# A change to a kernel

A Trainium2 kernel in raw Bass. Each change is traced through the code before it is run; then its result is given, and at the end why.

## The inputs

From the reference program:

~~~python
D_MODEL = 1024
BATCH = 1
SEQ = 1024
DEPTH = 1
BRANCH_WIDTH = D_MODEL // 2
HEAD_DIM = 64
N_BRANCH = 4
CONV_WIDTH_A = BRANCH_WIDTH
CONV_K = 3
NSA_HEADS = BRANCH_WIDTH // HEAD_DIM
NSA_KV_GROUPS = 2
NSA_REP = NSA_HEADS // NSA_KV_GROUPS
NSA_WIDTH = NSA_HEADS * HEAD_DIM
KV_WIDTH = NSA_KV_GROUPS * HEAD_DIM
CMP_BLOCK = 32
CMP_STRIDE = 16
SLC_BLOCK = 64
SLC_TOPN = 16
WIN = 512
Q_BLOCK = 128
NEG = -1e30
FORCE = 1e6
POOL_WINDOWS = (2, 4, 8, 16)
POOL_GROUPS = len(POOL_WINDOWS)
POOL_GROUP_DIM = BRANCH_WIDTH // POOL_GROUPS
POOL_WIDTH = BRANCH_WIDTH
SGU_CHUNK = 128
SGU_GROUPS = 4
SGU_WIDTH = BRANCH_WIDTH
SGU_GROUP_DIM = SGU_WIDTH // SGU_GROUPS
D_FF = 2816
FF_CONV_K = 3
RMS_EPS = 1e-6
IN_SPLITS = (CONV_WIDTH_A, CONV_WIDTH_A, CONV_WIDTH_A, NSA_WIDTH, 6 * KV_WIDTH, 3 * NSA_HEADS,
             POOL_WIDTH, 2 * SGU_WIDTH, N_BRANCH * D_MODEL)
N_IN = sum(IN_SPLITS)
kernel_name = 'hybrid_gated_parallel_mixer'
_drawn_inputs = setup_inputs
def setup_inputs(seed: int = 0) -> dict:
    key = jax.random.key(seed)
    k = jax.random.split(key, 20)
    f32 = jnp.float32
    nrm = lambda kk, shape: jax.random.normal(kk, shape, f32)
    L = DEPTH
    return {
        'x': nrm(k[0], (BATCH, SEQ, D_MODEL)),
        'norm1_g': 1.0 + 0.1 * nrm(k[1], (L, D_MODEL)),
        'w_in': nrm(k[2], (L, D_MODEL, N_IN)) * D_MODEL ** -0.5,
        'conv_a_w': nrm(k[3], (L, CONV_K, CONV_WIDTH_A)) * CONV_K ** -0.5,
        'qk_norm_g': 1.0 + 0.1 * nrm(k[4], (L, 4, HEAD_DIM)),
        'cmp_pe': 0.5 * nrm(k[5], (L, 2, CMP_BLOCK, HEAD_DIM)),
        'cmp_w1': nrm(k[6], (L, 2, CMP_BLOCK * HEAD_DIM, HEAD_DIM)) * (CMP_BLOCK * HEAD_DIM) ** -0.5,
        'cmp_w2': nrm(k[7], (L, 2, HEAD_DIM, HEAD_DIM)) * HEAD_DIM ** -0.5,
        'pool_w': nrm(k[8], (L, POOL_GROUPS, POOL_GROUP_DIM, POOL_GROUP_DIM)) * POOL_GROUP_DIM ** -0.5,
        'pool_scale': 1.0 + 0.1 * nrm(k[9], (L, POOL_WIDTH)),
        'sgu_norm_g': 1.0 + 0.1 * nrm(k[10], (L, SGU_WIDTH)),
        'sgu_w': nrm(k[11], (L, SGU_GROUPS, SGU_CHUNK, SGU_CHUNK)) * SGU_CHUNK ** -0.5,
        'sgu_b': 1.0 + 0.1 * nrm(k[12], (L, SGU_GROUPS, SGU_CHUNK)),
        'w_branch': nrm(k[13], (L, N_BRANCH, BRANCH_WIDTH, D_MODEL)) * BRANCH_WIDTH ** -0.5,
        'w_o': nrm(k[14], (L, D_MODEL, D_MODEL)) * D_MODEL ** -0.5,
        'norm2_g': 1.0 + 0.1 * nrm(k[15], (L, D_MODEL)),
        'w_up': nrm(k[16], (L, D_MODEL, 2 * D_FF)) * D_MODEL ** -0.5,
        'conv_ff_w': nrm(k[17], (L, FF_CONV_K, D_FF)) * FF_CONV_K ** -0.5,
        'w_down': nrm(k[18], (L, D_FF, D_MODEL)) * D_FF ** -0.5,
    }
def setup_inputs(seed=0):
    import zlib
    import numpy as np
    out = dict(_drawn_inputs(seed))
    spreads = {}
    factors = {'qk_norm_g': 8.0, 'sgu_norm_g': 2.76}
    for name, (base, spread) in spreads.items():
        noise = np.random.default_rng([zlib.crc32(name.encode()), seed]).standard_normal(out[name].shape)
        drawn = base * np.exp(spread * noise) if base else spread * noise
        out[name] = __import__('jax').numpy.asarray(drawn.astype(out[name].dtype))
    for name, factor in factors.items():
        out[name] = (out[name] * factor).astype(out[name].dtype)
    return out
~~~

## The kernel

This version passes the check below. Parts that the changes do not touch are left out, as marked.

~~~python
from contextlib import ExitStack
import numpy as np
import concourse.bass as bass
from concourse import mybir
ALU = mybir.AluOpType
ACT = mybir.ActivationFunctionType
F32 = mybir.dt.float32
F32R = mybir.dt.float32r
BF16 = mybir.dt.bfloat16
AX = mybir.AxisListType.X
P = 128
S = 1024
DM = 1024
BW = 512
HD = 64
GROUPS = 2
REP = 4
CMP_STRIDE = 16
CMP_BLOCK = 32
# ... lines 20 to 24 left out
TT = S // P
KT = DM // P
BK = BW // P
FT = D_FF // P
HALF = 512
NCMP = (S - CMP_BLOCK) // CMP_STRIDE + 1
CW = NCMP + 1
L16 = CMP_BLOCK // 2
# ... lines 33 to 39 left out
QW = REP * HD
GW = 3 * REP
PW = QW + 6 * HD + GW
SPLITS = 7
SPLIT_ORDER = (6, 0, 2, 3, 1, 4, 5)
# ... lines 45 to 47 left out
POOL_SPLITS = (4, 5)
SPLIT_DMAS = {c: 2 if 2 <= c < 6 else 1 for c in SPLIT_ORDER}
C_CA = 0
C_CF = C_CA + 3 * BK
C_PS = C_CF + 3 * FT
CHAN = C_PS + BK
DMA_SCRATCH = 2048
SBUF_BASE = 16512
SBUF_LOW = (DMA_SCRATCH - 16384) / 1024
KB = 1024
# ... lines 58 to 60 left out
class Chain:
    def __init__(self, eng, sem):
        self.eng, self.sem, self.n, self.base, self.at = eng, sem, 0, 0, 0
    def enter(self, i, per_turn):
        self.base, self.at, self.per_turn = i * per_turn, self.n, per_turn
# ... lines 66 to 73 left out
    def link(self, ins):
        self.mark(ins)
        self.wait()
STAGES = (("merge1", 16, 16), ("conv", 12, 12), ("merge0", 16, 16), ("v", 4, 0), ("pool", 4, 4), ("merge2", 16, 16),
          ("u", 4, 4), ("merge3", 16, 16), ("wo", 8, 0), ("ff", 0, 0))
PIECE = {name: sum(n for _, n, _ in STAGES[:i]) for i, (name, _, _) in enumerate(STAGES)}
CHUNK = {name: sum(n for _, _, n in STAGES[:i]) for i, (name, _, _) in enumerate(STAGES)}
# ... lines 81 to 99 stand in the diff
            tasks.append((i, "cmp", 0, CW, 1, g))
    return tasks
# ... lines 102 to 113 left out
def attention_slots(tasks):
# ... lines 115 to 117 left out
    last_unit = [first_unit[n] + tasks[n][4] - 1 for n in range(len(tasks))]
    slots, at = [], EARLY
    early = [(p,) + pieces[p] for p in range(EARLY)]
    for u in range(len(units) + LAG + 4):
        slot = dict(n=u, pieces=[], unit=None, values=None, turn=None, sum=None, final=None, evacuate=None)
# ... lines 123 to 143 left out
def build(nc, x, norm1_g, w_in, conv_a_w, qk_norm_g, cmp_pe, cmp_w1, cmp_w2, pool_w, pool_scale,
          sgu_norm_g, sgu_w, sgu_b, w_branch, w_o, norm2_g, w_up, conv_ff_w, w_down, out):
    tasks = attention_tasks()
    early, slots, last_unit, UNITS, PIECES = attention_slots(tasks)
# ... lines 148 to 155 left out
    with ExitStack() as ctx:
        def place(name, at_kb, shape, dt):
            return nc.alloc_sbuf_tensor_at(name, shape, dt, offset=SBUF_BASE + int(at_kb * KB))
        def sem(name):
            return ctx.enter_context(nc.semaphore(name))
# ... lines 161 to 167 left out
        w1 = place("w1", 72, [P, 2, L16, HD], F32)
# ... lines 169 to 171 left out
        wp_h = place("wp_h", 104, [P, KT, PW], F32R)
        wp_l = place("wp_l", 104 + KT * PW * 4 / KB, [P, KT, PW], F32R)
# ... lines 174 to 185 left out
        xn = place("xn", SBUF_LOW, [P, 2, DM], F32)
        norm1_b = place("norm1_b", SBUF_LOW + 8, [P, DM], F32)
        proj = place("proj", 186.125, [P, 2, PW], F32)
# ... lines 189 to 195 stand in the diff
        ring_h = place("ring_h", 104, [P, 2, 1024], F32R)
        ring_l = place("ring_l", 112, [P, 2, 1024], F32R)
# ... lines 198 to 252 left out
        def small(name, shape, dt=F32):
            n = int(np.prod(shape[1:])) * (2 if dt == BF16 else 4)
            t = place(name, cur[0], shape, dt)
            cur[0] += -(-n // 32) * 32 / KB
            assert cur[0] <= 207.8, cur[0]
            return t
        ident = small("ident", [P, P])
        identb = small("identb", [P, P], BF16)
        tri = small("tri", [P, P], BF16)
        wstart = small("wstart", [P, P], BF16)
        cmask = small("cmask", [P, TT, CW], BF16)
# ... lines 264 to 270 stand in the diff
        qa = small("qa", [P, 6])
        qr = small("qr", [P, 6])
        qy = small("qy", [P, 6])
        qt = small("qt", [P, 6])
# ... lines 275 to 290 stand in the diff
        const_loaded = sem("const_loaded")
        const2_loaded = sem("const2_loaded")
        w1_loaded = sem("w1_loaded")
        chan_turned = sem("chan_turned")
        chan_done = sem("chan_done")
# ... lines 296 to 300 left out
        xT_done = sem("xT_done")
# ... lines 302 to 309 left out
        wp_loaded = [sem(f"wp_loaded{c}") for c in range(SPLITS)]
        wph_pool = sem("wph_pool")
        wpl_pool = sem("wpl_pool")
        wph_done = sem("wph_done")
        wpl_done = sem("wpl_done")
        proj_done = sem("proj_done")
# ... lines 316 to 318 left out
        qn_done = sem("qn_done")
        qkh_done = sem("qkh_done")
        qkl_done = sem("qkl_done")
# ... lines 322 to 329 stand in the diff
        glog_done = sem("glog_done")
        gate_done = sem("gate_done")
# ... lines 332 to 335 left out
        s_done = sem("s_done")
# ... lines 337 to 414 left out
        dve_chain = sem("dve_chain")
        w_in_k = w_in[0].rearrange("(k p) n -> p k n", p=P)
        def wp_piece(t, c):
            if c < 2:
                return t[:, 4 * c:4 * c + 4, 0:QW]
            if c < 6:
                return t[:, 2 * (c - 2):2 * (c - 2) + 2, QW:QW + 6 * HD]
            return t[:, :, QW + 6 * HD:PW]
        def raw_piece(g, c):
            if c < 2:
                return raw[:, c, 0:4 * QW].rearrange("p (k n) -> p k n", k=4)
            if c < 6:
                return kv_raw[g][:, c - 2, :].rearrange("p (k n) -> p k n", k=2)
            return graw[:, :, :]
# ... lines 429 to 439 left out
        def turned_heads(T):
            return (2, 6, 7, P) if T == LAST else (4, 5, 6, 0)
# ... lines 442 to 448 stand in the diff
            b = first_bank + 2 * (t % 2)
# ... lines 450 to 465 left out
        def _(sp):
            def load_x(t):
                sp.dma_start(x_in[:, t, :], x[0, t * P:(t + 1) * P, :]).then_inc(x_loaded[t], 16)
            def projection_weights(g, c):
                if c < 2:
                    sp.dma_start(raw_piece(g, c), w_in_k[:, 4 * c:4 * c + 4,
                            COL_Q + g * QW:COL_Q + (g + 1) * QW]).then_inc(wp_loaded[c], 16)
                elif c < 6:
                    for k in range(2):
                        sp.dma_start(kv_columns(g, c, k), kv_source(g, c, k)).then_inc(wp_loaded[c], 16)
                else:
                    sp.dma_start(graw[:, :, :], w_in_k[:, :,
                            COL_GATE + g * GW:COL_GATE + (g + 1) * GW]).then_inc(wp_loaded[c], 16)
# ... lines 479 to 486 left out
            load_x(2)
# ... lines 488 to 496 stand in the diff
            sp.wait_ge(sq_done, JUNK)
            load_x(TT - 1)
            sp.wait_ge(xn_done, 4)
            for j in range(2):
                for half in range(2):
                    rows = cmp_w1[0, j, half * L16 * HD:(half + 1) * L16 * HD, :]
                    sp.dma_start(w1[half * HD:(half + 1) * HD, j, :, :],
                                  rows.rearrange("(l d) e -> d l e", d=HD)).then_inc(w1_loaded, 16)
            sp.wait_ge(wpl_done, SPLITS - len(POOL_SPLITS))
# ... lines 506 to 512 stand in the diff
                sp.dma_start(dst, src).then_inc(piece_loaded[slot], 16)
            def ring_piece(slot, k=KT):
                return raw[:, slot, 0:k * P].rearrange("p (k n) -> p k n", k=k)
            def load_merge(b, turn, m0):
# ... lines 517 to 519 left out
                for a in range(2):
                    load(turn * 4 + (m0 + 2 * a), 0, ring_piece(0), w_in_k[:, :, bass.ds(g0[a], P)])
# ... lines 522 to 528 stand in the diff
                col = (BW, 2 * BW, 0)[c % 3] + (c // 3) * P
# ... lines 530 to 590 left out
        def _(pool):
            nc.gpsimd.memset(ident[:, :], 0.0).then_inc(consts_made, 1)
# ... lines 593 to 604 left out
            nc.gpsimd.affine_select(out=cmask[:, :, :], in_=cmask[:, :, :], compare_op=ALU.is_ge, fill=NEG,
                                    base=1 - CMP_BLOCK, pattern=[[P, TT], [-CMP_STRIDE, CW]],
                                    channel_multiplier=1).then_inc(consts_made, 1)
            nc.gpsimd.affine_select(out=any31[:, :], in_=any31[:, :], compare_op=ALU.is_ge, fill=0.0,
# ... lines 609 to 624 stand in the diff
                    pool.wait_ge(both_done, both_at[n] + 1)
                if n >= MAXIMA:
                    pool.wait_ge(s_done, last_unit[n - MAXIMA] + 1)
# ... lines 628 to 630 left out
            pool.wait_ge(proj_done, NTILES)
            make_shift(0)
            for slot in slots:
# ... lines 634 to 639 stand in the diff
                    o = [o_gated[:, (3 * i + b) % 4, :] for b in range(3)]
                    nc.gpsimd.tensor_tensor(o[0], o[0], o[1], ALU.add).then_inc(pool_chain, 1)
                    pool.wait_ge(pool_chain, i + 1)
                    nc.gpsimd.tensor_tensor(o[0], o[0], o[2], ALU.add).then_inc(summed, 1)
            pool.wait_ge(ol_done, NTILES)
# ... lines 645 to 670 left out
            with pool.Fori(0, SEVENS) as t:
# ... lines 672 to 676 left out
                nc.gpsimd.tensor_tensor(s1, raw_block[2], raw_block[3], ALU.add).then_inc(side_done, 1)
# ... lines 678 to 684 left out
        def _(act):
# ... lines 686 to 699 left out
            def high_x(t, half):
                act.wait_ge(xT_done if half else xT_first, t + 1)
                nc.scalar.activation(actT_h[:, 4 * half:4 * half + 4, t * P:(t + 1) * P], x_half(t, half),
                                     ACT.Copy).then_inc(xh_done if half else xh_first, 1)
            def high_weights(g, c):
                act.wait_ge(wp_loaded[c], (g + 1) * 16 * SPLIT_DMAS[c])
                if g:
                    act.wait_ge(*((wp_half, 1) if c in (0, 2, 3) else (proj_done, TT)))
                nc.scalar.activation(wp_piece(wp_h, c), raw_piece(g, c), ACT.Copy).then_inc(wph_done, 1)
# ... lines 709 to 723 left out
            def evacuate_transposes(T):
                g, t = divmod(T, TT)
                act.wait_ge(qkT_done, T + 1)
# ... lines 727 to 733 left out
                nc.scalar.activation(kcT[0:HD, :, t * P:(t + 1) * P], kc[0:HD, :, :], ACT.Copy)
# ... lines 735 to 746 stand in the diff
                nc.scalar.activation(xa[0:NCMP, 0, 1:2], xa[0:NCMP, 0, 0:1], ACT.Sqrt).then_inc(compress_act, 1)
            def compressed_keys(g, step):
                act.wait_ge(compress_pe, step)
                nc.scalar.activation(kcAB[g][:, :, 0:NCMP], bank[:, compress_bank(g), 384:384 + 2 * CW].rearrange(
                    "p (a n) -> p a n", a=2)[:, :, 0:NCMP], ACT.Copy).then_inc(compress_act, 1)
# ... lines 752 to 757 stand in the diff
            def heads_root(T):
                act.wait_ge(qa_done, T + 1)
                nc.scalar.activation(qr[:, :], qa[:, :], ACT.Sqrt).then_inc(qr_done, 1)
            def high_heads(T):
                g, t = divmod(T, TT)
                after(act, qkT_done, 0, T - 1)
                act.wait_ge(qn_done, T + 1)
                d = dup[:, T % 2, :, :]
                nc.scalar.activation(d[:, 0:REP, 0:HD].bitcast(F32R), qkn[:, 0:REP, :], ACT.Copy)
                kd = d[:, 4:8, :].rearrange("p (t a) (u d) -> p t a u d", a=2, u=2)
                for ty in range(2):
# ... lines 769 to 820 stand in the diff
                    nr = CW if tasks[n][1] == "cmp" else P
                    act.wait_ge(s_done, u + 1)
# ... lines 823 to 826 left out
                    nc.scalar.activation(pT_h[0:nr, u % RING, :], pT[0:nr, u % RING, :], ACT.Copy).then_inc(pth_done, 1)
                if slot["evacuate"] is not None:
                    n = slot["evacuate"]
                    act.wait_ge(pv_done, last_unit[n] + 1)
                    after(act, turned, 0, n - 1)
                    nc.scalar.activation(oT[:, n % 2, :], bank[0:HD + 1, 5 + n % 2, :], ACT.Copy).then_inc(evac_done, 1)
# ... lines 833 to 839 stand in the diff
            def high(m, slot, dst, src):
                act.wait_ge(piece_loaded[slot], (m // 2) * 16 + 16 if isinstance(m, int) else m)
                nc.scalar.activation(dst, src, ACT.Copy).then_inc(ph_done, 1)
            def high_ring(turn, per, m, c, slot, k=KT):
                act.wait_ge(piece_loaded[slot], turn * (per // 2 * 16) + (m // 2 * 16 + 16))
                act.wait_ge(mm_done, turn * per + (c + 1))
                nc.scalar.activation(ring_h[:, slot, 0:k * P], raw[:, slot, 0:k * P], ACT.Copy).then_inc(ph_done, 1)
            def merge(b, turn, m0, c0, t0, last=False, beside=None, beside_at=0):
                sig = sig_0 if b == 0 else sig_all
                for a in range(2):
                    for p in (2 * a, 2 * a + 1):
# ... lines 851 to 853 left out
                        if p == 2 * a:
# ... lines 855 to 858 left out
                            nc.scalar.activation(sig[:, a, :], flat[:, p * 1024:(p + 1) * 1024],
                                    ACT.Sigmoid).then_inc(sig_done, 1)
# ... lines 861 to 863 left out
            for c in range(3 * BK):
# ... lines 865 to 867 left out
                if c % 3 == 0:
# ... lines 869 to 871 left out
                    nc.scalar.activation(conv_c[:, q % 2, :], flat[:, (ck_ % 4) * 1024:(ck_ % 4 + 1) * 1024],
                            ACT.Copy).then_inc(convc_done, 1)
                if c % 3 == 2:
                    act.wait_ge(freed, 4 + ck_ + 1)
                    nc.scalar.activation(outb_h[:, q, :], conv_o[:, q % 2, :], ACT.Copy).then_inc(obh_done, 1)
# ... lines 877 to 1081 left out
        def _(dve):
            ch = Chain(dve, dve_chain)
# ... lines 1084 to 1099 left out
            def value_ones(g, zero):
                for a, one in ((v_h[g], 1.0), (v_l[g], 0.0)):
                    ch.link(nc.vector.tensor_scalar(a[:, :, :, HD:HD + 1],
                                                    zero[:, 0:2 * TT].rearrange("p (a t) -> p a t", a=2).unsqueeze(3),
                                                    0.0, one, ALU.mult, ALU.add))
# ... lines 1105 to 1123 left out
            def low_weights(g, c):
                order = SECOND_ORDER if g else SPLIT_ORDER
                dve.wait_ge(wph_done, g * (SPLITS - len(POOL_SPLITS)) + order.index(c) + 1)
                nc.vector.tensor_tensor(wp_piece(wp_l, c), raw_piece(g, c), wp_piece(wp_h, c).bitcast(F32),
                                        ALU.subtract).then_inc(wpl_done, 1)
# ... lines 1129 to 1159 left out
            def heads_inverse(T):
                inverse_root(qa[:, :], qr[:, :], qy[:, :], qt[:, :], 6, qr_done, T + 1)
            def evacuate_keys(T):
                g, t = divmod(T, TT)
                dve.wait_ge(qkT_done, T + 1)
                nc.vector.tensor_copy(kAB[g][:, :, t * P:(t + 1) * P],
                                      bank[:, turned_heads(T)[1], :].rearrange("p (a n) -> p a n", a=4)).then_inc(evk_done, 1)
            def heads_normed(T):
                pr = proj[:, T % 2, :]
                q = pr[:, 0:QW].rearrange("p (r d) -> p r d", d=HD)
                k = pr[:, QW:QW + 6 * HD].rearrange("p (t d) -> p t d", d=HD)[:, 2:6:2, :]
                nc.vector.tensor_tensor(qkn[:, 0:4, :], q, qy[:, 0:4].unsqueeze(2).broadcast_to([P, 4, HD]),
                        ALU.mult)
                ch.link(nc.vector.tensor_tensor(qkn[:, 4:6, :], k,
                        qy[:, 4:6].unsqueeze(2).broadcast_to([P, 2, HD]), ALU.mult))
                nc.vector.tensor_tensor(qkn[:, 0:4, :], qkn[:, 0:4, :],
                        gains[:, 0:1, :].broadcast_to([P, 4, HD]), ALU.mult)
                nc.vector.tensor_tensor(qkn[:, 4:6, :], qkn[:, 4:6, :], gains[:, 2:4, :],
                        ALU.mult).then_inc(qn_done, 1)
            def low_heads(T):
# ... lines 1180 to 1189 left out
                nc.vector.tensor_tensor(v_l[g][:, :, t, 0:HD], kv[:, 3:6:2, :], v_h[g][:, :, t, 0:HD].bitcast(F32),
                                        ALU.subtract).then_inc(qkl_done, 1)
            def row_maximum(at, n, r0, heads, c, w):
# ... lines 1193 to 1196 left out
                                        AX, ALU.max, negate=True).then_inc(max_done, 1)
                if at + 1 == piece_end[n] and n in wide:
# ... lines 1199 to 1204 stand in the diff
                    dve.wait_ge(const2_loaded, 16)
                    ch.link(nc.vector.tensor_scalar(gains[:, 0, :], gains[:, 0, :], HD ** -0.5, None, ALU.mult))
# ... lines 1207 to 1211 left out
                if T + 2 < TT:
                    low_x(T + 2, 0)
# ... lines 1214 to 1241 stand in the diff
                dve.wait_ge(compress_pe, step)
                b = compress_bank(g)
# ... lines 1244 to 1249 left out
                nc.vector.tensor_scalar(xa[0:NCMP, 0, 0:1], xa[0:NCMP, 0, 3:4], 1.0 / HD, EPS, ALU.mult,
                        ALU.add).then_inc(compress_dve, 1)
            def compressed_norm(g, rooted, step=0):
                inverse_root(xa[0:NCMP, 0, 0:1], xa[0:NCMP, 0, 1:2], xa[0:NCMP, 0, 2:3], xa[0:NCMP, 0, 3:4], 1, compress_act, rooted)
                ch.link(nc.vector.tensor_scalar(ck[0:NCMP, :], ck[0:NCMP, :], xa[0:NCMP, 0, 2:3], None, ALU.mult))
                ch.link(nc.vector.tensor_tensor(ck[0:NCMP, :], ck[0:NCMP, :], gains[0:NCMP, 1, :], ALU.mult))
                if step:
                    dve.wait_ge(compress_pe, step)
                twice = ck[0:NCMP, :].unsqueeze(1).broadcast_to([NCMP, 2, HD])
                ch.link(nc.vector.tensor_copy(ckd[0:NCMP, 0, :, :].bitcast(F32R), twice))
# ... lines 1260 to 1273 stand in the diff
                nc.vector.tensor_tensor(pT_l[0:nr, u % RING, :], pT[0:nr, u % RING, :],
                                        pT_h[0:nr, u % RING, :].bitcast(F32), ALU.subtract).then_inc(ptl_done, 1)
            last = None
            for slot in slots:
                for piece in slot["pieces"]:
                    row_maximum(*piece)
# ... lines 1280 to 1294 stand in the diff
                    if n == 0:
                        dve.wait_ge(gate_done, 1)
# ... lines 1297 to 1306 left out
                    nc.vector.tensor_tensor(o_gated[:, n % 4, :].rearrange("p (r d) -> p r d", r=REP), o[:, :, 0:HD],
                                            wgt[:, :].unsqueeze(2).broadcast_to([P, REP,
                                                    HD]), ALU.mult).then_inc(gated, 1)
# ... lines 1310 to 1316 stand in the diff
            def low(turn, per, m, dst, src, hi):
                dve.wait_ge(ph_done, turn * per + (m + 1))
                nc.vector.tensor_tensor(dst, src, hi.bitcast(F32), ALU.subtract).then_inc(pl_done, 1)
# ... lines 1320 to 1322 left out
            def merge(b, turn, m0, c0, t0, last=False, beside=None, beside_at=0):
                sig = sig_0 if b == 0 else sig_all
                for a in range(2):
# ... lines 1326 to 1339 left out
                    else:
                        nc.vector.tensor_tensor(dst, dst, sig[:, a, :], ALU.add).then_inc(acc_done, 1)
# ... lines 1342 to 1595 left out
            def seven(u, last=False):
# ... lines 1597 to 1630 left out
                nc.vector.tensor_tensor(ffd[:, :], ffd[:, :], bank[:, 1, :], ALU.add).then_inc(other_done, 1)
# ... lines 1632 to 1653 left out
        def _(pe):
            pe.wait_ge(consts_made, 12)
            def turn_x(t, half):
# ... lines 1657 to 1665 left out
                ins.then_inc(xT_done if half else xT_first, 1)
            for t in range(2):
                for half in range(2):
# ... lines 1669 to 1674 stand in the diff
                    pe.wait_ge(chan_done, 1)
# ... lines 1676 to 1679 left out
                ins.then_inc(qkT_done, 1)
# ... lines 1681 to 1701 left out
            def rows(at, n, r0, heads, c, w):
# ... lines 1703 to 1706 left out
                else:
                    b = at % 2
                    after(pe, max_done, 0, max(at - 1, EARLY))
                    if at < EARLY + 2:
                        pe.wait_ge(pcopy_done, LAST)
# ... lines 1712 to 1726 left out
            for T in range(NTILES):
# ... lines 1728 to 1732 left out
                for k in range(KT):
                    if T >= 2 and k == 2:
# ... lines 1735 to 1751 stand in the diff
                    nc.tensor.matmul(B, xh, wp_h[:, k, QW:PW], start=first, stop=False)
                    nc.tensor.matmul(A, xh, wp_l[:, k, 0:QW], start=False, stop=False)
                    nc.tensor.matmul(B, xh, wp_l[:, k, QW:PW], start=False, stop=False)
                    nc.tensor.matmul(A, xl, wp_h[:, k, 0:QW], start=False, stop=last)
                    ins = nc.tensor.matmul(B, xl, wp_h[:, k, QW:PW], start=False, stop=last)
                    if T == TT - 1 and k == 3:
# ... lines 1758 to 1780 stand in the diff
            transposes(LAST - 1)
            def scores(u, n, j):
# ... lines 1783 to 1801 left out
                nc.tensor.matmul(o, ones[:, 0:nr], shift[:, n % MAXIMA, :, :], start=False,
                        stop=True).then_inc(s_done, 1)
            def values(u, n, j):
# ... lines 1805 to 1813 left out
                o = bank[0:HD + 1, 5 + n % 2, :]
# ... lines 1815 to 1826 stand in the diff
                if slot["n"] == KEYS_0 + 2:
                    pe.wait_ge(compress_act, 3)
                if slot["n"] == HEADS_LAST:
                    transposes(LAST)
# ... lines 1831 to 1844 stand in the diff
                if slot["n"] == 0:
                    pe.wait_ge(pcopy_done, NTILES)
# ... lines 1847 to 1867 left out
            pe.wait_ge(ol_done, NTILES)
# ... lines 1869 to 2106 left out
~~~

## The check

Each version is built for the chip and then run in the instruction-level simulator with its race detector on. The run must end, and the outputs must be finite and agree with the reference within bounds. A version can fail by a data race, a semaphore race, a deadlock, NaN or inf, wrong values, a read of memory that it has not written, or a refusal by the build. The simulator fills memory that was never written with NaN and refuses most reads of bytes that still belong to an earlier tile.

## Change 1, to the kernel above

~~~diff
--- before.py
+++ after.py
@@ -81,19 +81,19 @@
 def after(eng, semaphore, base, n):
     if n > 0:
         eng.wait_ge(semaphore, base + n)
-TILE_ORDER = list(range(TT - 1, -1, -1))
+TILE_ORDER = [list(range(TT - 1, -1, -1)), list(range(TT))]
 NTILES = GROUPS * TT
 EARLY = 8
-EARLY_TILE = NTILES - 1 - EARLY // 2
+EARLY_TILE = NTILES - EARLY // 2
 LAST = NTILES - 1
-KEYS_0 = 2
-HEADS_LAST = 5
-COMPRESS_FILL = {6: (0, 1), 7: (2, 3)}
-SECOND_1, VALUES_1, ROOT_1, KEYS_1 = 9, 10, 12, 14
+KEYS_0 = 3
+HIGH_LAST, HEADS_LAST = 4, 6
+COMPRESS_FILL = {7: (0,), 8: (1,), 9: (2,), 10: (3,)}
+SILU_1, SECOND_1, VALUES_1, ROOT_1, KEYS_1 = 11, 12, 12, 14, 16
 def attention_tasks():
     tasks = []
     for g in range(GROUPS):
-        for i in TILE_ORDER:
+        for i in TILE_ORDER[g]:
             first = max(0, i - WIN // P)
             tasks.append((i, "slc", 0, (i + 1) * P, i + 1, g))
             tasks.append((i, "win", first * P, (i + 1 - first) * P, i + 1 - first, g))
@@ -189,7 +189,8 @@
         dup = place("dup", 191.25, [P, 2, 10, P], F32)
         qkn = place("qkn", 201.25, [P, 6, HD], F32)
         ones = place("ones", 186.25, [P, P], F32R)
-        h1 = [place(f"h1{g}", SBUF_LOW + 12.125 + 0.5 * g, [HD, 2, CW], F32) for g in range(GROUPS)]
+        h1 = [place(f"h1{g}", at, [HD, 2, CW], F32) for g, at in enumerate((SBUF_LOW + 12.125, 197.5))]
+        pe_rows = place("pe_rows", SBUF_LOW + 12.625, [P, 2, 2, HD], F32)
         ck = place("ck", 187, [CW, HD], F32)
         ck2 = place("ck2", 187.25, [CW, HD], F32)
         ckd = place("ckd", 187.5, [CW, 2, 2, HD], F32)
@@ -264,7 +265,7 @@
         gains = small("gains", [P, 4, HD])
         chan = small("chan", [P, CHAN])
         graw = small("graw", [P, KT, GW])
-        glog = [small("glog0", [P, TT, GW]), place("glog1", SBUF_LOW + 13.25, [P, TT, GW], F32)]
+        glog = [small("glog0", [P, TT, GW]), place("glog1", SBUF_LOW + 13.625, [P, TT, GW], F32)]
         any31 = small("any31", [P, 1])
         ssq = small("ssq", [P, TT])
         xa = small("xa", [P, 2, 4])
@@ -275,16 +276,13 @@
         nmx = small("nmx", [P, MAXIMA, 2, REP])
         wgt = small("wgt", [P, REP])
         wtmp = small("wtmp", [P, REP])
-        peT = small("peT", [P, 2, L16])
-        cbias = small("cbias", [HD, 2])
         kcAB = [place(f"kcAB{g}", at, [P, 2, CW], F32R) for g, at in enumerate((140, 196.25))]
         va = place("va", 202.25, [P, 4, TT], F32)
         vc_h = [place(f"vc_h{g}", at, [CW, HD + 1], F32R) for g, at in enumerate((144.75, 196.75))]
         vc_l = [place(f"vc_l{g}", at, [CW, HD + 1], F32R) for g, at in enumerate((145.03125, 197.03125))]
         w2 = place("w2", 145.375, [HD, 2, HD], F32)
         zc = place("zc", 186.25, [P, 2 * CW], F32)
-        chan_rows = place("chan_rows", SBUF_LOW + 12, [CHAN, P], F32)
-        pe_rows = place("pe_rows", SBUF_LOW + 12.5, [2 * L16, P], F32)
+        chan_rows = place("chan_rows", SBUF_LOW + 12.125, [CHAN, P], F32)
         bank = ctx.enter_context(nc.psum_tensor("bank", [P, 8, HALF], F32))
         flat = bank[:, :, :].rearrange("p b n -> p (b n)")
         x_loaded = [sem(f"x_loaded{t}") for t in range(TT)]
@@ -322,8 +320,8 @@
         qkT_done = sem("qkT_done")
         evq_done = sem("evq_done")
         evk_done = sem("evk_done")
-        cbias_mm = sem("cbias_mm")
-        cbias_done = sem("cbias_done")
+        pe_loaded = sem("pe_loaded")
+        placed_done = sem("placed_done")
         compress_pe = sem("compress_pe")
         compress_act = sem("compress_act")
         compress_dve = sem("compress_dve")
@@ -442,7 +440,7 @@
         def compress_bank(g):
             return 2 if g else 7
         def unit_of_tile(g, t):
-            return last_unit[3 * (g * TT + TILE_ORDER.index(t)) + 2]
+            return last_unit[3 * (g * TT + TILE_ORDER[g].index(t)) + 2]
         def wo_low(k):
             return wo_l0[:, k, :] if k < 2 else wo_l2[:, k - 2, :]
         def turned_tile(first_bank, t):
@@ -488,9 +486,9 @@
             for at, src, n in ((C_CA, conv_a_w[0].rearrange("j c -> (j c)"), 3 * BK),
                                (C_CF, conv_ff_w[0].rearrange("j c -> (j c)"), 3 * FT), (C_PS, pool_scale[0], BK)):
                 sp.dma_start(chan_rows[at:at + n, :], src.rearrange("(k p) -> k p", p=P)).then_inc(const_loaded, 16)
-            for j in range(2):
-                sp.dma_start(pe_rows[j * L16:(j + 1) * L16, :].rearrange("l (h d) -> l h d", h=2),
-                             cmp_pe[0, j].rearrange("(h l) d -> l h d", h=2)).then_inc(const_loaded, 16)
+            for b in range(P // L16):
+                sp.dma_start(pe_rows[b * L16:(b + 1) * L16, :, :, :],
+                             cmp_pe[0].rearrange("j (h l) d -> l j h d", h=2)).then_inc(pe_loaded, 16)
             for t in range(3, TT - 1):
                 load_x(t)
             sp.dma_start(w2[:, :, :], cmp_w2[0].rearrange("j d e -> d j e")).then_inc(const2_loaded, 16)
@@ -506,7 +504,7 @@
             sp.wait_ge(xn_done, TT)
             for c in SECOND_ORDER:
                 projection_weights(1, c)
-            sp.wait_ge(wpl_done, GROUPS * (SPLITS - len(POOL_SPLITS)))
+            sp.wait_ge(wpl_done, GROUPS * SPLITS - len(POOL_SPLITS))
             def load(m, slot, dst, src):
                 sp.wait_ge(pl_done, m + 1)
                 sp.sem_inc(passed, 1)
@@ -522,7 +520,7 @@
                     load(turn * 4 + (m0 + 2 * a + 1), 1, ring_piece(1, BK), wb[:, :, bass.ds(y0[a], P)])
             def sp_value(v):
                 return v if isinstance(v, int) else sp.snap(v)
-            sp.wait_ge(s_done, unit_of_tile(1, 2) + 1)
+            sp.wait_ge(s_done, unit_of_tile(1, 5) + 1)
             with sp.Fori(0, KT // 2) as t:
                 load_merge(1, t, PIECE["merge1"])
             for c in range(3 * BK):
@@ -609,16 +607,24 @@
                                     base=1 - CMP_BLOCK, pattern=[[0, 1]], channel_multiplier=1).then_inc(consts_made, 1)
             pool.wait_ge(consts_made, 11)
             nc.gpsimd.tensor_copy(identb[:, :], ident[:, :]).then_inc(consts_made, 1)
-            for g in range(GROUPS):
-                if g:
-                    pool.wait_ge(proj_done, g * TT)
-                for m, c in enumerate(POOL_SPLITS):
-                    pool.wait_ge(wp_loaded[c], (g + 1) * 16 * SPLIT_DMAS[c])
-                    nc.gpsimd.tensor_copy(wp_piece(wp_h, c), raw_piece(g, c)).then_inc(wph_pool, 1)
-                for m, c in enumerate(POOL_SPLITS):
-                    pool.wait_ge(wph_pool, g * len(POOL_SPLITS) + m + 1)
-                    nc.gpsimd.tensor_tensor(wp_piece(wp_l, c), raw_piece(g, c), wp_piece(wp_h, c).bitcast(F32),
-                                            ALU.subtract).then_inc(wpl_pool, 1)
+            def place_added(T):
+                pool.wait_ge(qn_done, T + 1)
+                after(pool, qkT_done, 0, T - 1)
+                if T == 0:
+                    pool.wait_ge(pe_loaded, 16 * (P // L16))
+                raw_heads = proj[:, T % 2, QW:QW + 2 * HD].rearrange("p (j d) -> p j d", d=HD)
+                nc.gpsimd.tensor_tensor(dup[:, T % 2, 8:10, :].rearrange("p j (h d) -> p j h d", h=2),
+                                        raw_heads.unsqueeze(2).broadcast_to([P, 2, 2, HD]), pe_rows[:, :, :, :],
+                                        ALU.add).then_inc(placed_done, 1)
+            for m, c in enumerate(POOL_SPLITS):
+                pool.wait_ge(wp_loaded[c], 16 * SPLIT_DMAS[c])
+                nc.gpsimd.tensor_copy(wp_piece(wp_h, c), raw_piece(0, c)).then_inc(wph_pool, 1)
+            for m, c in enumerate(POOL_SPLITS):
+                pool.wait_ge(wph_pool, m + 1)
+                nc.gpsimd.tensor_tensor(wp_piece(wp_l, c), raw_piece(0, c), wp_piece(wp_h, c).bitcast(F32),
+                                        ALU.subtract).then_inc(wpl_pool, 1)
+            for T in range(LAST):
+                place_added(T)
             def make_shift(n):
                 pool.wait_ge(max_done, piece_end[n])
                 if tasks[n][3] > HALF:
@@ -634,6 +640,8 @@
                 for at, n, *_ in slot["pieces"]:
                     if at + 1 == piece_end[n]:
                         make_shift(n)
+                if slot["n"] == 2:
+                    place_added(LAST)
                 if slot["sum"] is not None:
                     i = slot["sum"]
                     pool.wait_ge(gated, 3 * i + 3)
@@ -735,12 +743,11 @@
                 lo = CMP_STRIDE if t == 0 else 0
                 nc.scalar.activation(kcT[HD:P, :, t * P + lo - CMP_STRIDE:(t + 1) * P - CMP_STRIDE],
                                      kc[HD:P, :, lo:P], ACT.Copy).then_inc(evq_done, 1)
-            def compressed_silu(g, step):
+            def compressed_sigmoid(g, step):
                 act.wait_ge(compress_pe, step)
-                act.wait_ge(cbias_done, 1)
                 for j in range(2):
-                    ins = nc.scalar.activation(h1[g][:, j, 0:NCMP], bank[0:HD, compress_bank(g), j * HD:j * HD + NCMP], ACT.Silu,
-                                               bias=cbias[:, j:j + 1])
+                    ins = nc.scalar.activation(h1[g][:, j, 0:NCMP], bank[0:HD, compress_bank(g), j * HD:j * HD + NCMP],
+                                               ACT.Sigmoid)
                 ins.then_inc(compress_act, 1)
             def compressed_root(step):
                 act.wait_ge(compress_dve, step)
@@ -752,6 +759,7 @@
             def projected(T):
                 act.wait_ge(proj_done, T + 1)
                 after(act, qkl_done, 0, T - 1)
+                after(act, placed_done, 0, T - 1)
                 nc.scalar.activation(proj[:, T % 2, 0:QW], bank[:, 2 * (T % 2), 0:QW], ACT.Copy)
                 nc.scalar.activation(proj[:, T % 2, QW:PW], bank[:, 2 * (T % 2) + 1, 0:PW - QW],
                                      ACT.Copy).then_inc(pcopy_done, 1)
@@ -769,52 +777,50 @@
                     nc.scalar.activation(kd[:, ty, 0, :, :].bitcast(F32R),
                                          qkn[:, 4 + ty, :].unsqueeze(1).broadcast_to([P, 2, HD]), ACT.Copy)
                 pv = proj[:, T % 2, QW:QW + 6 * HD].rearrange("p (t d) -> p t d", d=HD)
-                cd = d[:, 8:10, :].rearrange("p t (u d) -> p t u d", u=2)
-                nc.scalar.activation(cd, pv[:, 0:2, :].unsqueeze(2).broadcast_to([P, 2, 2, HD]), ACT.Copy)
                 nc.scalar.activation(v_h[g][:, :, t, 0:HD], pv[:, 3:6:2, :], ACT.Copy).then_inc(qkh_done, 1)
             for T in range(LAST):
                 g, t = divmod(T, TT)
                 if T == TT - 1:
-                    high_weights(1, 6)
-                    high_weights(1, 1)
+                    for c in (6, 1, 4, 5):
+                        high_weights(1, c)
                 projected(T)
                 heads_root(T)
                 if T >= 1:
                     evacuate_transposes(T - 1)
                 if T == TT + 2:
-                    compressed_silu(0, 1)
+                    compressed_sigmoid(0, 1)
                 if T + 2 < TT:
                     high_x(T + 2, 0)
                 if T + 3 < TT:
                     input_squares(T + 3)
+                if T == TT - 2:
+                    for c in (0, 2, 3):
+                        high_weights(1, c)
                 high_heads(T)
                 if T + 2 < TT:
                     high_x(T + 2, 1)
                 if T + 3 < TT:
                     input_root(T + 3)
-                if T == TT - 2:
-                    for c in (0, 2, 3):
-                        high_weights(1, c)
             projected(LAST)
             evacuate_transposes(LAST - 1)
-            compressed_root(1)
+            compressed_root(2)
             heads_root(LAST)
             for slot in slots:
-                if slot["n"] == 2:
+                if slot["n"] == HIGH_LAST:
                     high_heads(LAST)
                 if slot["n"] == KEYS_0 + 1:
                     compressed_keys(0, 3)
                 if slot["n"] == HEADS_LAST:
                     evacuate_transposes(LAST)
-                if slot["n"] == SECOND_1 - 1:
-                    compressed_silu(1, 4)
+                if slot["n"] == SILU_1:
+                    compressed_sigmoid(1, 4)
                     act.wait_ge(glog_done, NTILES)
                     for g in range(GROUPS):
                         ins = nc.scalar.activation(glog[g][:, :, :], glog[g][:, :, :], ACT.Sigmoid)
                     ins.then_inc(gate_done, 1)
-                if slot["n"] == ROOT_1 - 1:
-                    compressed_root(3)
-                if slot["n"] == KEYS_1:
+                if slot["n"] == ROOT_1:
+                    compressed_root(5)
+                if slot["n"] == KEYS_1 + 1:
                     compressed_keys(1, 6)
                 if slot["unit"]:
                     u, n, j = slot["unit"]
@@ -833,7 +839,7 @@
                 if slot["final"] is not None:
                     i = slot["final"]
                     act.wait_ge(final_done, i + 1)
-                    q0 = TILE_ORDER[i % TT] * P
+                    q0 = TILE_ORDER[i // TT][i % TT] * P
                     nc.scalar.activation(outg_h[i // TT][:, :, q0:q0 + P],
                                          bank[:, 2, 0:2 * P].rearrange("p (b n) -> p b n", b=2), ACT.Copy).then_inc(oh_done, 1)
             act.wait_ge(pv_done, UNITS)
@@ -1199,6 +1205,10 @@
                     dve.wait_ge(max_done, at + 1)
                     nc.vector.tensor_tensor(nmx[:, n % MAXIMA, 0, :], nmx[:, n % MAXIMA, 0, :],
                                             nmx[:, n % MAXIMA, 1, :], ALU.min).then_inc(both_done, 1)
+            def compressed_silu(g, rooted):
+                dve.wait_ge(compress_act, rooted)
+                a = bank[0:HD, compress_bank(g), 0:2 * HD].rearrange("p (j n) -> p j n", j=2)[:, :, 0:NCMP]
+                nc.vector.tensor_tensor(h1[g][:, :, 0:NCMP], h1[g][:, :, 0:NCMP], a, ALU.mult).then_inc(compress_dve, 1)
             for T in range(LAST):
                 heads_squares(T)
                 if T == 0:
@@ -1214,28 +1224,28 @@
                 heads_normed(T)
                 if T == 0:
                     dve.wait_ge(chan_turned, 1)
-                    ch.link(nc.vector.tensor_copy(chan[:, :], bank[:, 6, 0:CHAN]))
-                    nc.vector.tensor_copy(peT[:, :, :], bank[:, 6, CHAN:CHAN + 2 * L16].rearrange("p (j l) -> p j l",
-                            j=2)).then_inc(chan_done, 1)
+                    nc.vector.tensor_copy(chan[:, :], bank[:, 6, 0:CHAN]).then_inc(chan_done, 1)
                 if T + 3 < TT:
                     input_mean(T + 3)
-                if EARLY_TILE <= T + 1 < LAST:
+                if T == TT - 2:
+                    dve.wait_ge(xT_done, TT)
+                    value_ones(1, ident)
+                    for c in (0, 2, 3):
+                        low_weights(1, c)
+                if EARLY_TILE <= T + 1 <= LAST:
                     row_maximum(*early[2 * (T + 1 - EARLY_TILE)])
                 low_heads(T)
-                if EARLY_TILE <= T + 1 < LAST:
+                if EARLY_TILE <= T + 1 <= LAST:
                     row_maximum(*early[2 * (T + 1 - EARLY_TILE) + 1])
+                if T == TT + 2:
+                    compressed_silu(0, 1)
                 if T + 2 < TT:
                     low_x(T + 2, 1)
                 if T + 3 < TT:
                     input_inverse(T + 3)
                 if T == TT - 2:
-                    dve.wait_ge(xT_done, TT)
-                    value_ones(1, ident)
-                    for c in (0, 2, 3, 6, 1):
+                    for c in (6, 1, 4, 5):
                         low_weights(1, c)
-                if T == TT - 1:
-                    dve.wait_ge(cbias_mm, 1)
-                    nc.vector.tensor_copy(cbias[:, :], bank[0:HD, 7, 0:128:64]).then_inc(cbias_done, 1)
             def compressed_pads(g):
                 nc.vector.tensor_scalar(kcAB[g][:, :, NCMP:CW], ident[:, 0:2].unsqueeze(2), 0.0, None, ALU.mult)
             def compressed_values(g, step):
@@ -1260,14 +1270,12 @@
                 nc.vector.tensor_tensor(ckd[0:NCMP, 1, :, :], twice, ckd[0:NCMP, 0, :, :],
                         ALU.subtract).then_inc(compress_dve, 1)
             dve.wait_ge(proj_done, NTILES)
+            dve.wait_ge(placed_done, LAST)
             nc.vector.tensor_scalar(ones[:, :], ident[:, :], 0.0, 1.0, ALU.mult, ALU.add)
             compressed_pads(0)
             compressed_values(0, 2)
             heads_squares(LAST)
             evacuate_keys(LAST - 1)
-            compressed_norm(0, 2)
-            heads_inverse(LAST)
-            heads_normed(LAST)
             def low_part(u, n, j):
                 dve.wait_ge(pth_done, u + 1)
                 nr = CW if tasks[n][1] == "cmp" else P
@@ -1280,15 +1288,23 @@
                 if last:
                     low_part(*last)
                 last = slot["unit"]
+                if slot["n"] == 0:
+                    compressed_norm(0, 2)
+                if slot["n"] == 1:
+                    heads_inverse(LAST)
                 if slot["n"] == 2:
+                    heads_normed(LAST)
+                if slot["n"] == HIGH_LAST:
                     low_heads(LAST)
                 if slot["n"] == HEADS_LAST:
                     evacuate_keys(LAST)
                     pad_compressed(1, ident)
                     compressed_pads(1)
-                if slot["n"] == VALUES_1:
+                if slot["n"] == SILU_1 + 1:
+                    compressed_silu(1, 4)
+                if slot["n"] == VALUES_1 + 1:
                     compressed_values(1, 5)
-                if slot["n"] == ROOT_1:
+                if slot["n"] == ROOT_1 + 1:
                     compressed_norm(1, 5, 3)
                 if slot["turn"] is not None:
                     n = slot["turn"]
@@ -1310,7 +1326,7 @@
                 if slot["final"] is not None:
                     i = slot["final"]
                     dve.wait_ge(oh_done, i + 1)
-                    q0 = TILE_ORDER[i % TT] * P
+                    q0 = TILE_ORDER[i // TT][i % TT] * P
                     nc.vector.tensor_tensor(outg_l[i // TT][:, :, q0:q0 + P],
                                             bank[:, 2, 0:2 * P].rearrange("p (b n) -> p b n", b=2),
                                             outg_h[i // TT][:, :, q0:q0 + P].bitcast(F32), ALU.subtract).then_inc(ol_done, 1)
@@ -1669,6 +1685,7 @@
                     turn_x(t, half)
             def transposes(T):
                 pe.wait_ge(qkl_done, T + 1)
+                pe.wait_ge(placed_done, T + 1)
                 after(pe, evq_done, 0, T)
                 after(pe, evk_done, 0, T)
                 if T == 0:
@@ -1735,17 +1752,19 @@
                         transposes(T - 2)
                     if k == 4 and 1 <= T < TT - 1:
                         turn_x(T + 1, 0)
-                    if EARLY_TILE <= T < LAST and k in (3, 6):
+                    if T >= EARLY_TILE and k in (3, 6):
                         if T == EARLY_TILE and k == 3:
-                            pe.wait_ge(compress_act, 1)
+                            pe.wait_ge(compress_dve, 1)
                         rows(*early[2 * (T - EARLY_TILE) + (k == 6)])
                     if g == 0 and k in (0, 4):
                         pe.wait_ge(xl_done if k else xl_first, t + 1)
                     if t == 0 and k in (0, 2, 4):
-                        ready = {0: 4, 2: 4, 4: 5} if g else {0: 3, 2: 4, 4: 5}
+                        ready = {0: 4, 2: 4, 4: 6} if g else {0: 3, 2: 4, 4: 5}
                         pe.wait_ge(wpl_done, g * (SPLITS - len(POOL_SPLITS)) + ready[k])
-                    if t == 0 and k in (4, 6):
-                        pe.wait_ge(wpl_pool, g * len(POOL_SPLITS) + {4: 1, 6: 2}[k])
+                    if T == 0 and k in (4, 6):
+                        pe.wait_ge(wpl_pool, {4: 1, 6: 2}[k])
+                    if T == TT and k == 6:
+                        pe.wait_ge(wpl_done, GROUPS * SPLITS - len(POOL_SPLITS))
                     xh, xl = (a[:, k, t * P:(t + 1) * P] for a in (actT_h, actT_l))
                     first, last = k == 0, k == KT - 1
                     nc.tensor.matmul(A, xh, wp_h[:, k, 0:QW], start=first, stop=False)
@@ -1758,23 +1777,14 @@
                         ins.then_inc(wp_half, 1)
                 ins.then_inc(proj_done, 1)
                 if T == 0:
-                    pe.wait_ge(const_loaded, 16 * 5)
-                    nc.tensor.transpose(bank[:, 6, 0:CHAN], chan_rows[:, :], ident[0:CHAN, 0:CHAN])
-                    nc.tensor.transpose(bank[:, 6, CHAN:CHAN + 2 * L16], pe_rows[:, :],
-                            ident[0:2 * L16, 0:2 * L16]).then_inc(chan_turned, 1)
+                    pe.wait_ge(const_loaded, 16 * 3)
+                    nc.tensor.transpose(bank[:, 6, 0:CHAN], chan_rows[:, :], ident[0:CHAN, 0:CHAN]).then_inc(chan_turned, 1)
                 if 1 <= T < TT - 1:
                     turn_x(T + 1, 1)
-                if T == TT - 1:
+                if T == TT + 1:
+                    pe.wait_ge(evq_done, TT)
                     pe.wait_ge(xl_done, TT)
                     pe.wait_ge(w1_loaded, 16 * 4)
-                    for j in range(2):
-                        for l in range(L16):
-                            ins = nc.tensor.matmul(bank[0:HD, 7, 64 * j:1 + 64 * j], w1[:, j, l, :],
-                                                   peT[:, j, l:l + 1], start=l == 0, stop=l == L16 - 1)
-                    ins.then_inc(cbias_mm, 1)
-                if T == TT + 1:
-                    pe.wait_ge(evq_done, TT)
-                    pe.wait_ge(cbias_done, 1)
                     compress_first(0, (0, 1, 2, 3))
             pe.wait_ge(max_done, EARLY)
             compress_second(0)
@@ -1815,12 +1825,12 @@
                 nc.tensor.matmul(o, vh, pT_h[0:nr, u % RING, :], start=j == 0, stop=False)
                 nc.tensor.matmul(o, vh, pT_l[0:nr, u % RING, :], start=False, stop=False)
                 nc.tensor.matmul(o, vl, pT_h[0:nr, u % RING, :], start=False, stop=j == blocks - 1).then_inc(pv_done, 1)
-            pe.wait_ge(compress_dve, 1)
+            pe.wait_ge(compress_dve, 2)
             for slot in slots:
                 if slot["n"] == 1:
                     pe.wait_ge(evq_done, LAST)
                 if slot["n"] == KEYS_0:
-                    pe.wait_ge(compress_dve, 2)
+                    pe.wait_ge(compress_dve, 3)
                     compress_turn(0)
                 if slot["n"] == LAG:
                     pe.wait_ge(evk_done, LAST)
@@ -1831,14 +1841,15 @@
                 if slot["n"] in COMPRESS_FILL:
                     pe.wait_ge(evq_done, NTILES)
                     compress_first(1, COMPRESS_FILL[slot["n"]])
-                if slot["n"] == SECOND_1:
+                if slot["n"] == 10:
                     pe.wait_ge(evk_done, NTILES)
-                    pe.wait_ge(compress_act, 4)
+                if slot["n"] == SECOND_1 + 1:
+                    pe.wait_ge(compress_dve, 4)
                     compress_second(1)
-                if slot["n"] == ROOT_1 + 1:
-                    pe.wait_ge(compress_dve, 4)
+                if slot["n"] == ROOT_1 + 2:
+                    pe.wait_ge(compress_dve, 6)
                     compress_turn(1)
-                if slot["n"] == KEYS_1 + 1:
+                if slot["n"] == KEYS_1 + 2:
                     pe.wait_ge(compress_act, 6)
                 for piece in slot["pieces"]:
                     rows(*piece)
~~~

### Trace

1. Hunks in order.
- Constants: `TILE_ORDER` per group; `EARLY_TILE` 16-1-4=11 becomes 12; slot numbers move.
- Placement: `h1[1]` at 197.5; `pe_rows` [P,2,2,HD] at SBUF_LOW+12.625; `glog1` at +13.625; `chan_rows` at +12.125; `peT`, `cbias` removed.
- Semaphores `pe_loaded`, `placed_done` replace `cbias_mm`, `cbias_done`.
- SP: eight `pe_rows` DMAs; `wpl_done` wait 12; `s_done` wait on `unit_of_tile(1, 5)`.
- Pool: splits 4, 5 for group 0 only; new `place_added` writes `dup[...,8:10]`.
- ACT: Sigmoid replaces Silu; `projected` waits `placed_done`; `cd` copy removed; group 1 weights reordered; `compressed_root` 2 and 5; slots move.
- DVE: new `compressed_silu`; `low_weights` reordered; tile LAST work moves into slots 0 to 4; `placed_done` wait before `ones`.
- PE: `placed_done` in `transposes`; early rows through LAST; bias matmuls removed; compress waits renumbered.

2. Space. SBUF_LOW = -14 KiB. `pe_rows` is 2*2*64*4 = 1024 B, +12.625 to +13.625. `glog1` is 8*12*4 = 384 B and ends at +14.0, offset 0 exactly. `chan_rows` (512 B) shares bytes with `h1[0]`, written at T=10, long after the transpose at T=0. `h1[1]` is 197.5 to 198.0, inside `dup` slot 1 (196.25 to 201.25), like `kcAB[1]`. Its write at ACT slot 11 follows `compress_pe >= 4`, which PE issues after `transposes(LAST)`, the last reader of that slot.

3. `const_loaded`: three DMAs remain, wait 16*3 = 48, the full count. `pe_loaded`: 128/16 = 8 DMAs, wait 128, the full count. Row p gets l = p mod 16, half h in columns h*64, which fits the shift by 16 of `kcT[HD:P]`. sigmoid(a)*a equals Silu(a). `compressed_silu` has one PSUM input on DVE, and `place_added` uses SBUF alone on Pool; both are legal.

4. `place_added(T)`. It reads `proj` slot T%2 after `qn_done >= T+1`, which follows the DVE reads of that tile in `heads_normed`. The overwrite `projected(T+2)` waits `placed_done >= T+1`. The `dup` write waits `qkT_done >= T-1`, so `transposes(T-2)` is finished; `transposes(T)` waits `placed_done >= T+1`. For T=15, Pool slot 2 needs `qn_done` 16 from DVE slot 2, and PE needs it at slot 6. `ones` (186.25) overlays `proj` slot 0, last read by `place_added(14)`; `dve.wait_ge(placed_done, LAST)` = 15 closes that.

5. Compress counts. `compress_dve`: silu0 1, values0 2, norm0 3, silu1 4 (slot 12), values1 5 (slot 13), norm1 6 (slot 15). `compress_act`: sigmoid0 1, root 2, keys0 3 (slot 4), sigmoid1 4 (11), root 5 (14), keys1 6 (17). PE waits `compress_dve` 1 at T=12, 2 before the slots, 3 at slot 3, 4 at 13, 6 at 16, and `compress_act` 6 at 18. Each value matches its producer, and each producer sits at an equal or earlier slot.

6. Group 1 weights, `wph_done`. ACT issues 0, 2, 3 at T=6 (values 6, 7, 8), then 6, 1, 4, 5 at T=7 (9 to 12). `low_weights` waits `5 + order.index(c) + 1` with `order = SECOND_ORDER`. `SECOND_ORDER` lies in lines 45 to 47, which are left out, and the diff has no hunk there, so it is unchanged. Does it hold 4 and 5? SP runs `for c in SECOND_ORDER: projection_weights(1, c)`, and the passing Pool code waited `wp_loaded[4]`, `wp_loaded[5]` for 64 at g=1. The printed lines show no other load of group 1, which points to all seven pieces being in it. In the passing code c=6, 1 were the 4th and 5th increments, which fits (0,2,3,6,1,4,5); then c=4 waits 11 and c=5 waits 12. `wpl_done` ends at 5+7 = 12 = 2*7-2, the SP and PE constant. At T=8: k=0 waits 9 (pieces 0,2,3,6), k=4 waits 11 (1 and 4, rows k=4,5), k=6 waits 12 (piece 5, k=6,7). Counts agree.

7. Is there a cycle at T=6, 7? ACT order: `projected(6)`, `heads_root(6)`, `evacuate_transposes(5)`, `high_weights(1,0)` waiting `wp_half` 1, then `high_heads(6)`. `wp_half` comes from PE at T=7, k=3. Before it PE runs `transposes(5)` at k=2, needing `qkl_done` 6, `placed_done` 6, `evq_done` 5, `evk_done` 5. All belong to tiles up to 5 and precede these blocks on their engines. `evacuate_transposes(5)` waits `qkT_done` 6 from that same call. PE finishes T=7 with no `turn_x` (T < 7 fails), so `proj_done` 8 arrives. DVE at T=6: low 0,2,3, `low_heads(6)`, then low 6,1,4,5 waiting `wph_done` 9 to 12. ACT issues these at the head of T=7, needing `proj_done` 8 and `wp_loaded`, before `projected(7)`. `transposes(6)` at T=8 needs `qkl_done` 7, raised earlier. The SP loads wait `xn_done` 8 and line 505, group 0 counts. No cycle forms.

8. Removed Pool block. Its `proj_done >= 8` wait guarded the overwrite of `wp_h` pieces 4, 5; `high_weights` supplies `(proj_done, TT)` for c outside (0,2,3). `wp_l` follows through `wph_done`. Pool's group 0 reads of `wp_h` precede PE tile 0 by `wpl_pool` 2.

9. Early rows. T=12..15 with k=3, 6 gives indices 0..7, eight pieces. DVE at T=11..14 gives `row_maximum` 0..7. Cycle test at T=12: DVE at T=11 waits for piece 0, issued by PE at T=12, k=3, after `transposes(10)` and `compress_dve` 1 (DVE T=10). Both precede it. `low_heads(11)` follows, needed by `transposes(11)` at T=13. At T=15, piece 7 is read in DVE T=14, then `max_done` 8 releases `compress_second(0)`. The bank used for early pieces is in lines left out. The wait on `compress_dve` 1 covers the last reader of bank 7, which is now DVE.

10. Removed PE block. `xl_done >= 8` and `w1_loaded >= 64` move in front of `compress_first(0)` at T=9, so bank 7 is free of `x_half` readers and `w1` is loaded.

11. Moved tail. `heads_inverse(15)` needs `qr_done` 16, raised by ACT before its slots. `compressed_norm(0, 2)` at slot 0 needs the root, also before the slots. `va` at 202.25 overlaps `qkn` rows 4:6, now live until slot 4; the users of `va` are left out. The gate Sigmoid moves to slot 11, and DVE waits `gate_done` at turn 0; the slot of turn 0 and LAG are left out. Task 0 has 8 units, so its turn comes after 8+LAG, and ACT slot 11 needs only PE slot 10.

12. Group 1 order 0..7. Tile 5 is sixth in both orders, as tile 2 was before, so the SP release keeps its position in tile count. Which bytes the merge loads overlay is left out. `q0` is indexed alike on ACT and DVE. Group 1 cmp tasks come after 60+ units, past `compress_act` 6 at slot 18.

13. Weighing. No printed line shows a fault. The riskiest new access is Pool's read of `proj` slot 0 against the `ones` write, closed by `dve.wait_ge(placed_done, LAST)`. Remaining risk lies in unprinted overlays (`va`, merge loads) and slot timing, where a data race would be the likeliest failure. The forecast is a pass.

Verdict before the run: it passes the check (chance of passing: 62 in 100).

### Result

The version passed the check. It also gave the right result on a Trainium2 chip.

## Why change 1 passed

A near version failed with a data race:

~~~text
RaceCondition: Single-core race (core 0)
WRITE(ck_95) without proper synchronization with prior op READ(proj_88) which is Pool instruction #36, but this WRITE is only synchronized with Pool instructions through #35.
Prior Instruction I-719 :  PL TensorTensor wait:S[qkT_done]>=13 out=[dt.float32@dup_89_set+1024:[[2560, 128], [1, 256]]] in=[dt.float32@proj_88_set+256:[[1304, 128], [64, 2], [0, 2], [1, 64]], dt.float32@pe_rows_94_set:[[256, 128], [1, 256]]] op=AluOpType.add  update:S[placed_done]++1
Current Instruction I-4027 : DVE TensorCopy wait:S[compress_pe]>=2 out=[dt.float32@ck_95_set:[[64, 63], [1, 64]]] in=[dt.float32@bank_set+3840:[[4096, 63], [1, 64]]]  update:S[dve_chain]++1
~~~

From that version to this one:

~~~diff
--- before.py
+++ after.py
@@ -624,5 +624,5 @@
                 nc.gpsimd.tensor_tensor(wp_piece(wp_l, c), raw_piece(0, c), wp_piece(wp_h, c).bitcast(F32),
                                         ALU.subtract).then_inc(wpl_pool, 1)
-            for T in range(NTILES):
+            for T in range(LAST):
                 place_added(T)
             def make_shift(n):
@@ -641,4 +641,6 @@
                     if at + 1 == piece_end[n]:
                         make_shift(n)
+                if slot["n"] == 2:
+                    place_added(LAST)
                 if slot["sum"] is not None:
                     i = slot["sum"]
@@ -1269,4 +1271,5 @@
                         ALU.subtract).then_inc(compress_dve, 1)
             dve.wait_ge(proj_done, NTILES)
+            dve.wait_ge(placed_done, LAST)
             nc.vector.tensor_scalar(ones[:, :], ident[:, :], 0.0, 1.0, ALU.mult, ALU.add)
             compressed_pads(0)
~~~

The tightest place is the reuse of `proj` slot 0 by `ck`. `proj` starts at 186.125 KiB and `ck` covers 187 to 187.25 KiB, which is bytes 896 to 1152 of slot 0. The new `place_added` reads columns `QW:QW + 2 * HD`, bytes 1024 to 1536, so 128 bytes are shared.

The message names this pair. I-719 reads `proj_88_set+256` after `qkT_done>=13`, so it is `place_added(14)`. I-4027 writes `ck` after `compress_pe>=2`, the step that `compressed_values(0, 2)` waits for. PE raises that count after `transposes(13)`, which waits only `placed_done >= 14`; `transposes(LAST - 1)` comes later. That likely explains "through #35", one Pool instruction short.

`dve.wait_ge(placed_done, LAST)` asks for 15, the completion of `place_added(0)` to `place_added(14)`, and stands before `compressed_values(0, 2)` on DVE. Before the change these columns were read by the `cd` copy in `high_heads`, ahead of `qkh_done`, which `low_heads` likely waits for in lines left out.

The deciding rule is in the Trainium skill, "Trainium Architecture — The Big Picture": engines run in parallel and are ordered only by semaphores. The overlap comes from the `place` offsets in the code, the pair from the message.

The trace in hindsight. Step 4 found the deciding line but paired it with the wrong write. Step 13's "Pool's read of `proj` slot 0 against the `ones` write" is false: `ones` covers bytes 128 to 640 of slot 0, Pool reads 1024 to 1536, and the colliding write is `ck` (896 to 1152), never examined. Step 12's "Tile 5 is sixth in both orders" is false: it is sixth ascending, third descending. Step 11's "ACT slot 11 needs only PE slot 10" is false: that slot also holds `act.wait_ge(glog_done, NTILES)` before the gate Sigmoid. Step 6 inferred `SECOND_ORDER`; steps 2, 7, 9, 11 and 12 leaned on left-out lines. The pass fits that order, and settles in the simulator the doubts over `va`, the merge loads and slot timing.

To carry over. When a read of a hand-placed buffer moves to another engine, turn the columns it reads into byte offsets and list every tensor placed over those bytes. Check that each such tensor's next write is ordered after the new reader's last read of that slot, as by a wait on that reader's semaphore at the count of that read.
